# A change to a kernel

A Trainium2 kernel in raw Bass. Each change is traced through the code before it is run; then its result is given, and at the end why.

## The inputs

From the reference program:

~~~python
D_MODEL = 1024
BATCH = 1
SEQ = 256
DEPTH = 2
N_MEM = 256
EPS = 1e-6
A_WIDTH = 512
CONV_WIDTH = 3
POOL_WINDOWS = (2, 4, 8, 16)
POOL_GROUP = 128
B_WIDTH = 512
C_HEADS = 8
C_LATENT = 128
C_HEAD_DIM = 64
IDX_HEADS = 8
IDX_DIM = 64
DSA_TOPK_MAX = 256
Q_BLOCK = 128
REL_BUCKETS = 32
REL_MAX_DIST = 128
D_HEADS = 4
D_KEY = 128
D_VAL = 128
CHUNK = 64
X_HEADS = 4
X_HEAD_DIM = 256
N_KEYS = 128
N_EXPERTS = 16384
PEER_HEADS = 8
PEER_QDIM = 256
PEER_HALF = 128
PEER_TOPK = 16
PEER_BLOCK = 128
EVEN_SPLITS = (512, 512, 512, 512)
ODD_SPLITS = (1024, 128, 512, 64, 8, 512, 512, 512, 512)
EVEN_IN = 2048
ODD_IN = 3784
MIX_WIDTH = 1024
BLOCK = 128
MLA_HEADS = 8
MLA_Q_LORA = 256
MLA_KV_LORA = 128
MLA_NOPE = 64
MLA_ROPE = 32
MLA_V = 64
ROPE_BASE = 10000.0
DIL_HEADS = 8
DIL_HEAD_DIM = 64
DIL_PATTERNS = ((128, 1), (512, 4), (2048, 16))
SWA_Q_HEADS = 16
SWA_KV_HEADS = 2
SWA_HEAD_DIM = 64
SWA_WINDOW = 128
D_FF = -(-8 * D_MODEL // (3 * 256)) * 256
N_ODD = DEPTH // 2
def setup_inputs(seed=0):
    out = dict(first_inputs(seed))
    for name, value in second_inputs(seed + 1).items():
        if name != "x":
            out[name + "_2"] = value
    return out
def setup_inputs(seed=0):
    import zlib
    import numpy as np
    out = dict(_drawn_inputs(seed))
    spreads = {}
    factors = {'even_pool_scale': 2.901,
     'odd_kv_norm': 8.0,
     'odd_hg_norm': 6.684,
     'mem_norm': 5.988,
     'xattn_norm': 7.456,
     'peer_norm': 4.487,
     'e_q_norm_2': 7.498,
     'e_kv_norm_2': 4.002,
     'ffn_norm_2': 2.745,
     'o_sinks_2': 3.558}
    for name, (base, spread) in spreads.items():
        noise = np.random.default_rng([zlib.crc32(name.encode()), seed]).standard_normal(out[name].shape)
        drawn = base * np.exp(spread * noise) if base else spread * noise
        out[name] = __import__('jax').numpy.asarray(drawn.astype(out[name].dtype))
    for name, factor in factors.items():
        out[name] = (out[name] * factor).astype(out[name].dtype)
    return out
~~~

## The kernel

This version passes the check below. Parts that the changes do not touch are left out, as marked.

~~~python
from contextlib import ExitStack
import concourse.bass as bass
from concourse import mybir
import numpy as np
P = 128
T = 256
NT = T // P
D = 1024
DC = D // P
EPS = 1e-6
BLK = 1024
SLOTS = 2
# ... lines 13 to 18 left out
NEG = -1.0e30
# ... lines 20 to 23 left out
D_FF = 2816
# ... lines 25 to 43 left out
NORMS = [("mix0", DC, "mix_norm", 0), ("mem", DC, "mem_norm", 0), ("x0", DC, "xattn_norm", 0),
# ... lines 45 to 48 left out
NORM_NO = {n[0]: i for i, n in enumerate(NORMS)}
# ... lines 50 to 53 left out
def attention_items(kind):
    heads = {"x0": 4, "x1": 4, "dsa": 8, "mla": 16, "swa": 16}[kind]
# ... lines 56 to 64 left out
def plan_groups():
# ... lines 66 to 87 left out
    def keys_values(l):
# ... lines 89 to 92 left out
        for hh in range(2):
            for tt in range(NT):
                g((x + "v", hh, tt), "act")
            for kp in range(4):
                blocks.append(((x + "v", hh, kp), ("rows", x + "v", hh, kp) if kp < 3 else (x + "v", hh, NT - 1)))
# ... lines 98 to 194 left out
    for m in range(13):
        g(("mla_in", m), "act")
        blocks.append((("mla_in", m, 0), ("mla_in", m)))
# ... lines 198 to 203 left out
    for kp in range(4):
        blocks.append((("vb", kp), ("rows", "vb", kp) if kp < 3 else ("vb", NT - 1)))
# ... lines 206 to 216 left out
    att("mla", "dve")
# ... lines 218 to 231 left out
    lin("swa_in", 9, "act")
# ... lines 233 to 235 left out
    att("swa", "dve")
# ... lines 237 to 242 left out
def build_stacks(nc, x, mem, vecs, cst, w_stream, iw_w, sinks, rel_bias, c_cnt, c_neg, c_masks, c_bucket,
                 c_rope, c_dil, c_swa, out):
    groups, blocks = plan_groups()
    NO = {key: n for n, (key, _) in enumerate(groups)}
    BNO = {key: n for n, (key, _) in enumerate(blocks)}
    reader = ["dve" if r == "both" else r for _, r in groups]
# ... lines 249 to 254 left out
    bank_of, before, holder, turn = [], [], {}, 0
    for n, (key, _) in enumerate(groups):
# ... lines 257 to 263 left out
    with ExitStack() as ctx:
        def sb(name, shape, dt=F32):
            return ctx.enter_context(nc.sbuf_tensor(name, shape, dt))
        def sem(name):
            return ctx.enter_context(nc.semaphore(name))
        def stage(*wanted):
            with ExitStack() as scope:
                held = [scope.enter_context(nc.sbuf_tensor(name, [P] + list(shape), dt)) for name, shape, dt in wanted]
                return [t[tuple([slice(None)] * (len(w[1]) + 1))] for t, w in zip(held, wanted)]
        AR = 32768 - DC * T
        h = stage(("h_before", [AR], F32), ("h", [DC, T], F32))[1]
        (gates,) = stage(("gates", [N_KEYS, T], F32))
        h_back, sums = stage(("h_back", [DC, T], F32), ("sums", [NT, D], F32))
        MEM0, ATT0 = AR - 2 * DC * T, AR - 2 * DC * T - 9344
        _, memH, memL = stage(("mem_before", [MEM0], F32), ("memH", [DC, T], F32R), ("memL", [DC, T], F32R))
        _, att_L, att_P, att_PT, att_O, att_OTH, att_OTL = stage(
# ... lines 280 to 282 left out
        ev_pv, ev_u, ev_c, ev_b, ev_cu, ev_z, ev_s0, ev_s1, ev_s2, ev_s3, ev_pool, ev_cnt, ycat, poolH, poolL, \
            ycatH, ycatL, mem_raw = stage(
# ... lines 285 to 291 left out
        _, rel_bucket, rel_rows = stage(("rel_before", [MEM0 - 1024], F32), ("rel_bucket", [512], F32),
                                        ("rel_rows", [512], F32))
        x_k, x_v, x_q = stage(("x_k", [8, 256], F32), ("x_v", [2, 1024], F32), ("x_q", [8, 256], F32))
        pr_qH, pr_qL, pr_s, pr_w, pr_v, pr_i, pr_if, pr_c, pr_cw, pr_eq, pr_m, x1_k, x1_v = stage(
            ("pr_qH", [16, 256], F32R), ("pr_qL", [16, 256], F32R), ("pr_s", [2, 16, 128], F32),
            ("pr_w", [16, 128], F32), ("pr_v", [2, 16, 16], F32), ("pr_i", [2, 16, 16], F32),
            ("pr_if", [2, 16, 16], F32), ("pr_c", [8, 256], F32), ("pr_cw", [8, 256], F32), ("pr_eq", [2048], F32),
            ("pr_m", [14, 8, 16], F32), ("x1_k", [2, 256], F32), ("x1_v", [2, 512], F32))
        pr_tv, pr_px, pr_pa, pr_pb, pr_paf, pr_pbf = [pr_m[:, k] for k in range(6)]
        pr_e, pr_g, pr_i1, pr_i2 = [[pr_m[:, 6 + 2 * k], pr_m[:, 7 + 2 * k]] for k in range(4)]
        od_q, od_ckv, od_ik, od_iq, od_hq, od_hf, od_hg, od_hi, od_ckvn, od_ckvT, od_iw, od_sel, od_relb, \
            od_yH, od_yL, od_neg, od_rel, od_sc, hg_A, hg_f, hg_QL0, hg_QL1, hg_KL0, hg_KL1, hg_dq, hg_dk, \
            hg_dq1, hg_dk1, hg_mask, hg_S, hg_X = stage(
                ("od_q", [8, 256], F32), ("od_ckv", [256], F32), ("od_ik", [256], F32), ("od_iq", [4, 256], F32),
                ("od_hq", [4, 256], F32), ("od_hf", [4, 256], F32), ("od_hg", [4, 256], F32),
                ("od_hi", [2, 512], F32), ("od_ckvn", [256], F32), ("od_ckvT", [2, 128], F32),
                ("od_iw", [2, 8], F32), ("od_sel", [2, 256], F32),
                ("od_relb", [16, 256], F32), ("od_yH", [8, 256], F32R), ("od_yL", [8, 256], F32R),
                ("od_neg", [2, 256], F32), ("od_rel", [2, 256], F32), ("od_sc", [2, 256], F32),
                ("hg_A", [1024], F32), ("hg_f", [1024], F32), ("hg_QL0", [1024], F32), ("hg_QL1", [1024], F32),
                ("hg_KL0", [1024], F32), ("hg_KL1", [1024], F32), ("hg_dq", [512], F32), ("hg_dk", [512], F32),
                ("hg_dq1", [512], F32), ("hg_dk1", [512], F32),
                ("hg_mask", [8, 128], F32), ("hg_S", [8, 128], F32), ("hg_X", [4, 128], F32))
# ... lines 315 to 329 stand in the diff
        sb("arena", [P, 32768])
        (sq,) = stage(("sq", [DC, T], F32))
        (onehot,) = stage(("onehot", [16, P], F32))
        act_in, wgtH, wgtL = stage(("act_in", [4, T], F32), ("wgtH", [2, T], F32R), ("wgtL", [2, T], F32R))
        sb("shared", [P, DC * T])
        hnH, hnL = sb("hnH", [P, DC, T], F32R), sb("hnL", [P, DC, T], F32R)
        ring = sb("ring", [P, SLOTS, 2 * BLK])
        wH, wL = sb("wH", [P, NBUF, BLK], F32R), sb("wL", [P, NBUF, BLK], F32R)
        act_out = sb("act_out", [P, 2, T])
        root_sb = act_out[:, 0, :]
        vec = sb("vec", [P, NVEC])
        con = sb("con", [P, NCST])
        iww = sb("iww", [P, DC, 8])
        snk = sb("snk", [P, 16])
        rb = sb("rb", [32, 8])
        slotT = sb("slotT", [P, 3, T])
        small = sb("small", [P, 96])
        eps = small[:, 80:81]
# ... lines 348 to 366 left out
        group_done = sem("group_done")
        read_by = {"act": sem("read_by_act"), "dve": sem("read_by_dve")}
        bank_high = sem("bank_high")
        slot_in = [sem(f"slot_in{i}") for i in range(SLOTS)]
        w_high, w_low = sem("w_high"), sem("w_low")
        v_done = sem("v_done")
        values, highs = sem("values"), sem("highs")
        sq_done, hn_done, gathered = sem("sq_done"), sem("hn_done"), sem("squares_gathered")
        chain_v, chain_a = sem("chain_v"), sem("chain_a")
        x_in, mem_in, con_in, cst_in, cnt_in, odd_in_s, rb_in, ml_in, sw_in = [
            sem(n) for n in ("x_in", "mem_in", "tables_in", "small_weights_in", "cnt_in", "odd_consts_in", "relb_in", "mla_consts_in",
                             "swa_bias_in")]
        h_parked, h_back_in, kv_back_in = [sem(n) for n in ("h_parked", "h_back_in", "x1_kv_back_in")]
        kv_parked = [sem(f"x1_kv_parked{i}") for i in range(2)]
        zero_done, ev_y, pooled = sem("zero_done"), sem("ev_y"), sem("pooled")
        att_logits, att_probs = sem("att_logits"), sem("att_probs")
        tops, exps, picks = sem("tops"), sem("exps"), sem("picks")
        onehots, weighted, wgt_high, wgt_low = [sem(n) for n in ("onehots", "weighted", "wgt_high", "wgt_low")]
        u_done, u_read, g_done, g_read = [sem(n) for n in ("u_done", "u_read", "g_done", "g_read")]
        act_parked = [sem(f"act_parked{i}") for i in range(2)]
        act_back = [sem(f"act_back{i}") for i in range(4)]
        act_sums, dve_sums = sem("act_sums"), sem("dve_sums")
        bucket_in, table_out, rows_out = [sem(n) for n in ("bucket_in", "rel_table_out", "relb_rows_out")]
        lb_max, lb_exp = sem("lb_max"), sem("lb_exp")
        hg_sig, hg_ln, hg_diff, hg_exp, hg_prod = [sem(n) for n in ("hg_sig", "hg_ln", "hg_diff", "hg_exp", "hg_prod")]
# ... lines 392 to 397 stand in the diff
        def relevance(tt, hd):
            if tt:
                return (hg_QL1, hg_KL1)[hd // 4][:, hd % 4 * T:(hd % 4 + 1) * T]
            return od_rel[:, hd % 2, 0:P]
        def freed_by(b):
            return blocks[b][1]
        def last_read(b):
            key = freed_by(b)
            if key[0] == "rows":
                return NO[(*key[1:-1], 0)] - 0.5
            if key[0] == "act":
                return len(groups)
            if key[0] == "ffd":
                return NO[(f"ffn{key[1]}d", key[2])] - 0.5
            return NO[(f"peer{key[1]}slotT", NT - 1)] if key[0] == "peer" else NO[key]
        def split_high(eng, b, i=0):
            eng.wait_ge(slot_in[b // 2 % SLOTS], i * 16 + 16 * (b // 4 + 1))
            if b >= NBUF:
# ... lines 416 to 420 left out
                elif key[0] == "rows":
# ... lines 422 to 426 left out
            eng.activation(wH[:, b % NBUF, :], raw(b), ACT.Copy).then_inc(w_high, 1)
# ... lines 428 to 446 left out
        def read_of(eng, key):
            n = NO[key]
            feed(eng, n)
            eng.wait_ge(read_by[reader[n]], rank[n])
# ... lines 451 to 455 left out
        for kind in ("x0", "dsa", "x1", "mla", "swa"):
# ... lines 457 to 462 left out
        ATT_SCALE = {"x0": 1.0, "x1": 1.0, "dsa": 128 ** -0.5, "swa": 64 ** -0.5}
        def att_scale(kind, hd):
            if kind == "mla":
                return 96 ** -0.5 if hd < 8 else 64 ** -0.5
            return ATT_SCALE[kind]
        def att_bias(kind, hd, tt):
            if kind == "dsa":
                return od_relb[:, tt * 8 + hd, :]
            if kind == "mla":
                return ml_neg[:, tt, :] if hd < 8 else ml_dil[:, (hd - 8) * 2 + tt, :]
            return sw_bias[:, hd * 2 + tt, :]
        ATT_V = {"x0": 256, "x1": 256, "dsa": 128, "mla": 64, "swa": 64}
# ... lines 475 to 487 left out
        def _(sp):
# ... lines 489 to 505 left out
        def _(pool):
            pool.dma_start(mem_raw, mem).then_inc(mem_in, 16)
            pool.dma_start(rel_bucket[0:32], c_bucket).then_inc(bucket_in, 16)
            for dst, src in ((iww[:, :, :], iw_w), (snk[:, :], sinks),
                             (rb[:, :], rel_bias)):
                pool.dma_start(dst, src).then_inc(cst_in, 16)
# ... lines 512 to 515 left out
            def park(l):
                pool.wait_ge(read_by["dve"], rank[NO[(f"x{l}o", DC - 1)]])
# ... lines 518 to 545 left out
            added(pool, "peer0")
            pool.dma_start(od_neg, c_neg).then_inc(odd_in_s, 16)
            pool.dma_start(hg_mask, c_masks).then_inc(odd_in_s, 16)
            pool.memset(hg_S, 0.0).then_inc(zero_done, 1)
            pool.memset(hg_KL0, 0.0).then_inc(zero_done, 1)
            pool.memset(hg_QL1, 0.0).then_inc(zero_done, 1)
            pool.memset(hg_KL1, 1.0).then_inc(zero_done, 1)
            pool.wait_ge(zero_done, 6)
            pool.memset(hg_KL1.rearrange("p (a b) -> p a b", b=P)[:, :, 0:1], 0.0).then_inc(zero_done, 1)
            pool.memset(hg_QL0, 0.0).then_inc(zero_done, 1)
            pool.wait_ge(group_done, NO[("iw", NT - 1)] + 1)
            pool.wait_ge(rows_out, 16)
            for tt in range(NT):
                src = bass.AP(tensor=relb_dram.tensor, offset=T - 1 - tt * P, ap=[[8 * 512 - 1, P], [512, 8], [1, T]])
                pool.dma_start(od_relb[:, tt * 8:(tt + 1) * 8, :], src).then_inc(rb_in, 16)
            pool.wait_ge(group_done, NO[("dsa", "OT", NT - 1, 1)] + 1)
            for buf in kv_parked:
                pool.wait_ge(buf, 16 * 6)
            pool.dma_start(x_k, x1k_dram).then_inc(kv_back_in, 16)
# ... lines 565 to 575 stand in the diff
                if i >= DEEP:
                    probs_done(pool, "swa", i - DEEP)
                span = att_span("swa", tt)
                pool.tensor_copy(att_L[:, i % DEEP, span:span + 1], snk[:, hd:hd + 1]).then_inc(sink_set, 1)
        @block.tensor
        def _(pe):
            at = [0]
            stands = [0]
            def bank(key):
                n = NO[key]
                assert n == at[0], (key, n, at[0])
                at[0] += 1
                reused(n)
                return psum[bank_of[n]]
            def reused(n):
                if before[n] is not None:
                    pe.wait_ge(read_by[reader[before[n]]], rank[before[n]])
            def w(key):
# ... lines 594 to 598 left out
            def product(dst, left, right, start, stop):
                (lh, ll), (rh, rl) = left, right
                pe.matmul(dst, lh, rh, start=start, stop=False, skip_group_check=True)
                pe.matmul(dst, lh, rl, start=False, stop=False, skip_group_check=True)
                return pe.matmul(dst, ll, rh, start=False, stop=stop, skip_group_check=True)
# ... lines 604 to 623 left out
            def lin(name, ms, src, nk=DC, per=1, width=P, rows=T, first=None, ready=None):
# ... lines 625 to 658 left out
            def spin(turns):
# ... lines 660 to 662 left out
                for _ in range(turns):
                    pe.matmul(psum[bank_of[n]][:, :], wH[:, b % NBUF, 0:P], wH[:, b % NBUF, 0:512], start=True, stop=True)
            def attention(kind, q_of, k_of, v_of):
                items = attention_items(kind)
                base = att_base[kind]
                hv = ATT_V[kind]
                for i in range(len(items) + ATT_LAG_O):
                    if i < len(items):
                        hd, tt = items[i]
                        span = att_span(kind, tt)
                        ps = bank((kind, "S", i))
                        qs, ks = q_of(hd), k_of(hd)
                        for c in range(len(qs)):
                            last = pe.matmul(ps[:, 0:span], qs[c][:, tt * P:(tt + 1) * P], ks[c][:, 0:span],
                                             start=(c == 0), stop=(c == len(qs) - 1))
                        last.then_inc(group_done, 1)
                    if i == ATT_LAG_PT:
                        spin(10)
                    j = i - ATT_LAG_PT
                    if 0 <= j < len(items):
                        hd, tt = items[j]
                        ps = bank((kind, "PT", j))
                        probs_done(pe, kind, j)
                        for s in range(att_span(kind, tt) // P):
                            last = pe.transpose(ps[:, s * P:(s + 1) * P], att_P[:, j % DEEP, s * P:(s + 1) * P], ident)
                        last.then_inc(group_done, 1)
                    j = i - ATT_LAG_O
                    if 0 <= j < len(items):
                        hd, tt = items[j]
                        ps = bank((kind, "O", j))
                        read_of(pe, (kind, "PT", j))
                        ns = att_span(kind, tt) // P
                        for s in range(ns):
                            last = pe.matmul(ps[:, 0:hv], att_PT[:, j % DEEP, s * P:(s + 1) * P], v_of(hd, s),
                                             start=(s == 0), stop=(s == ns - 1))
                        last.then_inc(group_done, 1)
                read_of(pe, (kind, "O", len(items) - 1))
                for tt in range(NT):
                    for half in range(2):
                        ps = bank((kind, "OT", tt, half))
                        for c in range(4):
                            cc = half * 4 + c
                            last = pe.transpose(ps[:, c * P:(c + 1) * P], att_O[:, tt, cc * P:(cc + 1) * P], ident)
                        last.then_inc(group_done, 1)
# ... lines 707 to 713 left out
            def cross(l):
# ... lines 715 to 725 left out
                attention(x, lambda hd: [x_q[:, 2 * hd + c, :] for c in range(2)],
# ... lines 727 to 730 left out
            def peer(l):
# ... lines 732 to 750 left out
                def evacuated(b):
                    pe.wait_ge(read_by[reader[held[b]]], rank[held[b]])
# ... lines 753 to 955 left out
            attention("dsa", lambda hd: [od_q[:, hd, :]], lambda hd: [od_ckvn], lambda hd, s: od_ckvT[:, s, :])
# ... lines 957 to 972 left out
            lin("mla_in", range(3), hn, first=lambda k: normed("mix2", k))
            for m in range(3, 13):
                lin("mla_in", [m], hn, width=96 if m in n96 else P)
# ... lines 976 to 981 left out
            for b in range(4):
                for e in range(2):
                    for s in range(2):
                        ps = bank(("uq", 2 * b + e, s))
                        blk = w(("uq", b))
                        for k in range(2):
                            o = ((e * 2 + s) * 2 + k) * 96
                            last = product(ps[0:96, 0:T], both(blk, FULL, slice(o, o + 96)),
                                           both((ml_nH, ml_nL), FULL, k), k == 0, k == 1)
                        last.then_inc(group_done, 1)
            for hd in range(8):
                ps = bank(("uk", hd))
                product(ps[0:96, 0:T], both(w(("uk",)), FULL, slice(hd * 96, (hd + 1) * 96)),
                        both((ml_nH, ml_nL), FULL, 2), True, True).then_inc(group_done, 1)
            for tt in range(NT):
                ps = bank(("va", tt))
                product(ps[:, :], both((ml_nH, ml_nL), FULL, 2, slice(tt * P, (tt + 1) * P)),
                        both(w(("va",)), FULL, slice(0, 512)), True, True).then_inc(group_done, 1)
# ... lines 1000 to 1009 stand in the diff
            ffn(0)
            rms("mix3")
            lin("swa_in", range(9), hn, first=lambda k: normed("mix3", k))
# ... lines 1013 to 1020 stand in the diff
            ffn(1)
            rms("final2")
            assert at[0] == len(groups)
        @block.scalar
        def _(act):
            links, reads, splits = [0], [0], [0]
            fed[id(act)] = [0, split_high, lambda b: True]
            def link(ins):
                links[0] += 1
                ins.then_inc(chain_a, 1)
                act.wait_ge(chain_a, links[0])
            def take(key):
                assert reader[NO[key]] == "act" and rank[NO[key]] == reads[0] + 1, key
                reads[0] += 1
                return filled(act, key)
            def root(key, n, dst=root_sb, cols=T):
                if key[0] == "norm" and key[1] not in ("mem", "x0"):
                    assert rank[NO[key]] == reads[0] + 1, key
# ... lines 1039 to 1041 left out
                else:
                    ps = take(key)
                act.activation(dst, ps[:, 0:cols], ACT.Sqrt, bias=eps,
                               scale=1.0 / n).then_inc(read_by["act"], 1)
            def high(dst, src, key=None):
# ... lines 1047 to 1051 left out
                act.activation(dst, src, ACT.Copy).then_inc(highs, 1)
            def high_of(key, dst, scale=1.0, src=lambda ps: ps[:, 0:T]):
                ps = filled(act, key)
                act.activation(dst, src(ps), ACT.Copy, scale=scale).then_inc(bank_high, 1)
# ... lines 1056 to 1061 left out
                        act.wait_ge(mem_in, 16)
                    elif name == "mix0":
                        act.wait_ge(x_in, 16)
                    elif name == "mix2":
                        act.wait_ge(hn_done, DC * NORM_NO["final"] + c + 1)
                    else:
                        adds = {"final": "peer1", "final2": "ffn1"}.get(name)
                        order = list(ADDS)
                        added(act, adds or order[order.index(name) - 1], c)
                    if i and c == 0 and name != "mix2":
                        act.wait_ge(hn_done, DC * i)
                    act.activation(sq[:, c, :], src[:, c, :], ACT.Square).then_inc(sq_done, 1)
                root(("norm", name), D)
                if name not in ("final", "final2"):
                    for c in range(DC):
                        high((memH if name == "mem" else hnH)[:, c, :], sq[:, c, :])
                        if c == 1:
                            feed(act, NO[("norm", name)] + 1)
# ... lines 1080 to 1085 stand in the diff
                act.activation(small[:, 82:83], eps, ACT.Exp)
                for i in range(len(items) + ATT_LAG_O):
                    if i < len(items):
                        hd, tt = items[i]
                        span = att_span(kind, tt)
                        b = base + i
                        if kind in ("x0", "x1"):
                            ps = take((kind, "S", i))
                        feed(act, NO[(kind, "S", i)])
                        if kind in ("mla", "swa"):
                            read_of(act, (kind, "S", i))
                        else:
                            act.wait_ge(att_logits, b + 1)
                        if i >= DEEP:
                            act.wait_ge(group_done, NO[(kind, "PT", i - DEEP)] + 1)
                        if i >= 8:
                            read_of(act, (kind, "O", i - 8))
                        nmax, total = small[:, i % 8:i % 8 + 1], small[:, 8 + i % 8:9 + i % 8]
                        if kind in ("x0", "x1"):
                            act.activation(att_P[:, i % DEEP, 0:span], ps[:, 0:span], ACT.Exp, bias=nmax,
                                           accum_out=total).then_inc(read_by["act"], 1)
                        else:
                            ext = span + (1 if kind == "swa" else 0)
                            if kind == "swa":
                                act.wait_ge(sink_set, i + 1)
                            act.activation(att_P[:, i % DEEP, 0:ext], att_L[:, i % DEEP, 0:ext], ACT.Exp, bias=nmax,
                                           scale=-1.0, accum_out=total).then_inc(att_probs, 1)
                    j = i - ATT_LAG_PT
                    if 0 <= j < len(items):
                        hd, tt = items[j]
                        span = att_span(kind, tt)
                        ps = take((kind, "PT", j))
                        if j >= DEEP:
                            act.wait_ge(group_done, NO[(kind, "O", j - DEEP)] + 1)
                        act.activation(att_PT[:, j % DEEP, 0:span], ps[:, 0:span], ACT.Copy).then_inc(read_by["act"], 1)
                for tt in range(NT):
                    for half in range(2):
                        high_of((kind, "OT", tt, half), att_OTH[:, half * 4:half * 4 + 4, tt * P:(tt + 1) * P],
                                src=lambda ps: ps[:, :].rearrange("p (a b) -> p a b", a=4))
            def cross(l):
                x = f"x{l}"
                if l == 0:
                    for m in range(8):
                        copy((x + "k", m), x_k[:, m, :])
                    squares(x)
                    for hh in range(2):
                        for tt in range(NT):
                            copy((x + "v", hh, tt), x_v[:, tt, hh * 512:(hh + 1) * 512], cols=512)
                else:
                    squares(x)
                for m in range(8):
                    copy((x + "q", m), x_q[:, m, :], scale=X_SCALE)
                attention(x)
            def peer(l):
                p = f"peer{l}"
                squares(p)
                for b in range(2):
                    for m in PEER_MS[b]:
                        high_of((p + "q", m), pr_q[0][:, m, :])
                    for tt in range(NT):
                        for f in range(2):
                            copy((p + "s", tt, b, f),
                                 pr_s[:, tt, 8 * b + 4 * f:8 * b + 4 * f + 4, :].rearrange("p a b -> p (a b)"), cols=512)
                if l == 0:
                    for m in range(8):
                        if m >= 2:
                            act.wait_ge(kv_parked[m % 2], 16 * (m // 2))
                        copy(("x1k", m), x1_k[:, m % 2, :])
                    for hh in range(2):
                        for tt in range(NT):
                            if hh:
                                act.wait_ge(kv_parked[tt], 16 * 5)
                            copy(("x1v", hh, tt), x1_v[:, tt, :], cols=512)
# ... lines 1159 to 1171 left out
                def gated(i, j):
                    act.wait_ge(g_done, i * 4 + (l * T // 4 + j + 1))
                    act.activation(gates[:, :, bass.ds(i * 16 + 4 * j, 4)],
                                   psacc[j][:, :].rearrange("p (t n) -> p n t", t=4), ACT.Copy).then_inc(g_read, 1)
# ... lines 1176 to 1179 left out
                def weights_high(i, c):
# ... lines 1181 to 1183 left out
                    act.activation(wgtH[:, c % 2, :].unsqueeze(1), gates[:, bass.ds(i * 4 + c, 1), :],
                                   ACT.Copy).then_inc(wgt_high, 1)
# ... lines 1186 to 1197 left out
                for tt in range(NT):
                    ps = take((p + "slotT", tt))
                    act.activation(slotT[:, :, tt * P:(tt + 1) * P], ps[:, 0:3 * P].rearrange("p (a b) -> p a b", a=3),
                                   ACT.Copy).then_inc(read_by["act"], 1)
# ... lines 1202 to 1204 left out
                for buf in kv_parked:
                    act.wait_ge(buf, 16 * 6)
# ... lines 1207 to 1235 left out
                for half in range(2):
                    act.activation(sums[:, 0, half * 512:(half + 1) * 512], psacc[half][:, :],
                                   ACT.Copy).then_inc(act_sums, 1)
            def ffn(l):
                f = f"ffn{l}"
                squares(f)
                for m in range(FC):
                    ps = take((f + "gu", m, 0))
                    if m >= 2:
                        read_of(act, (f + "gu", m - 2, 1))
                    act.activation(ff_s[:, m % 2, :], ps[:, 0:T], ACT.Silu).then_inc(read_by["act"], 1)
# ... lines 1247 to 1254 left out
            ps = take(("relb",))
            act.activation(rel_rows[0:8], ps[0:8, :], ACT.Copy).then_inc(read_by["act"], 1)
            for m in range(16):
                dst = ev_pv[:, m, 16:272] if m < 4 else (ev_u, ev_c, ev_b)[(m - 4) % 3][:, (m - 4) // 3, :]
                copy(("even_in", m), dst)
# ... lines 1260 to 1272 left out
            def odd_in(*ms):
                for m in ms:
                    copy(("odd_in", m), od[m])
# ... lines 1276 to 1282 left out
            def scores(tt):
                if tt:
                    act.wait_ge(group_done, NO[("level", LEVELS[-1], 1)] + 1)
                for hd in range(8):
                    ps = take(("is", tt, hd))
                    if tt == 0 and hd >= 2:
                        act.wait_ge(rel_used, hd - 1)
                    act.activation(relevance(tt, hd), ps[:, 0:(tt + 1) * P], ACT.Relu,
                                   scale=64 ** -0.5).then_inc(read_by["act"], 1)
            odd_in(CKV)
            act.wait_ge(read_by["act"], reads[0])
# ... lines 1294 to 1296 left out
            act.wait_ge(read_by["act"], reads[0])
# ... lines 1298 to 1302 left out
            copy(("ckvT",), od_ckvT.rearrange("p a b -> p (a b)"))
# ... lines 1304 to 1310 left out
            copy(("hi", 0), od_hi[:, 0, :], cols=512)
            decays(32, 64)
            copy(("hi", 1), od_hi[:, 1, :], cols=512)
# ... lines 1314 to 1318 left out
            act.wait_ge(read_by["act"], reads[0])
            act.activation(od_hg, od_hg, ACT.Silu).then_inc(silu_s, 1)
            odd_in(0, 1)
            copy(("level256",), hg_X.rearrange("p a b -> p (a b)"), cols=512)
            scores(0)
            odd_in(2)
            scores(1)
            for hd in range(4):
                copy(("ho", hd), hg_o[:, hd, :])
            act.wait_ge(read_by["act"], reads[0])
            act.activation(sq[:, 0:4, :], hg_o, ACT.Square).then_inc(ho_sq_s, 1)
            odd_in(3)
            root(("ho_sq",), 128, small[:, 48:56], 8)
            odd_in(4, 5, 6, 7)
            for half in range(2):
                high(od_yH[:, 4 + 2 * half:6 + 2 * half, :], hg_o[:, 2 * half:2 * half + 2, :],
                     ("ho_root", half))
            attention("dsa")
            for j in range(4):
                high_of(("yc", j), od_yH[:, j, :])
            cross(1)
            peer(1)
# ... lines 1341 to 1349 stand in the diff
                        act.activation(sq[:, c, :], src, ACT.Square).then_inc(cq_sq_s, 1)
                if m == 6:
                    root(("cq_sq",), 256)
                if m == 8:
                    act.wait_ge(values, splits[0] + 2)
                    root(("ckv2_sq",), 128)
                    for c in range(3):
                        high(ml_nH[:, c, :], ml_nf[:, c, :])
            for tt in range(NT):
                copy(("vb", tt), ml_vB[:, tt, :], cols=512)
            for hd in range(8):
                copy(("uk", hd), ml_k[0:64, hd, :], rows=64)
            for tt in range(NT):
                copy(("va", tt), ml_vA[:, tt, :], cols=512)
# ... lines 1364 to 1371 stand in the diff
            ffn(1)
            squares("final2")
            assert reads[0] == seen["act"]
        @block.vector
        def _(dve):
            links, reads, splits = [0], [0], [0]
            fed[id(dve)] = [0, split_low, lambda b: not any(b in r for r in pools)]
            def link(ins):
                links[0] += 1
                ins.then_inc(chain_v, 1)
                dve.wait_ge(chain_v, links[0])
            def take(key):
                assert reader[NO[key]] == "dve" and rank[NO[key]] == reads[0] + 1, key
                reads[0] += 1
                return filled(dve, key)
            def root(key, dst=root_sb):
                read_of(dve, key)
                link(dve.reciprocal(dst, dst))
            def low(dst, src, part):
                splits[0] += 1
                dve.wait_ge(highs, splits[0])
                return dve.tensor_tensor(dst, src, part.bitcast(F32), ALU.subtract)
            def low_of(key, dst, part, src=lambda ps: ps[:, 0:T]):
                ps = take(key)
                dve.wait_ge(bank_high, both_no[key] + 1)
                dve.tensor_tensor(dst, src(ps), part.bitcast(F32), ALU.subtract).then_inc(read_by["dve"], 1)
            def rms(name):
                _, _, gain, col = NORMS[NORM_NO[name]]
                src = mem_raw if name == "mem" else h
                dst = h if name == "final" else sq
# ... lines 1402 to 1406 left out
                dve.wait_ge(read_by["act"], rank[n])
                link(dve.reciprocal(root_sb, root_sb))
                for c in range(DC + 1):
                    if c == 3:
                        feed(dve, n + 1)
                    if c < DC:
                        dve.scalar_tensor_tensor(dst[:, c, :], src[:, c, :], V(gain, col + c), root_sb,
# ... lines 1414 to 1424 left out
            def add(name, nxt):
                for m in range(DC):
                    ps = take((ADDS[name], m))
                    dve.tensor_tensor(h[:, m, :], h[:, m, :], ps[:, 0:T], ALU.add).then_inc(read_by["dve"], 1)
                    gather(nxt, m - 1)
            def attention(kind):
# ... lines 1431 to 1433 left out
                for i in range(len(items) + ATT_LAG_O):
                    if i < len(items):
# ... lines 1436 to 1445 left out
                        else:
                            ps = take((kind, "S", i))
# ... lines 1448 to 1450 left out
                            if kind == "dsa":
                                dve.scalar_tensor_tensor(L[:, 0:span], ps[:, 0:span], scale, bias, ALU.mult,
                                                         ALU.add).then_inc(read_by["dve"], 1)
                                dve.wait_ge(read_by["dve"], reads[0])
                                logits, bias, turned = L[:, 0:span], od_sel[:, tt, 0:span], -1.0
                            if kind == "swa":
# ... lines 1457 to 1460 left out
                            else:
                                last.then_inc(read_by["dve"], 1)
                    j = i - ATT_LAG_O
                    if 0 <= j < len(items):
# ... lines 1465 to 1468 left out
                        ps = take((kind, "O", j))
                        dve.tensor_scalar(att_O[:, tt, hd * hv:(hd + 1) * hv], ps[:, 0:hv], inv, None,
                                          ALU.mult).then_inc(read_by["dve"], 1)
# ... lines 1472 to 1476 left out
            def peer(l):
# ... lines 1478 to 1507 left out
                for tt in range(NT):
# ... lines 1509 to 1525 left out
                    for s, (pos, dst) in enumerate(((pr_paf, pr_i1[tt]), (pr_pbf, pr_i2[tt]))):
                        link(dve.tensor_tensor(eq, spread(pos, 3, KTOP), ranks, ALU.is_equal))
                        link(dve.tensor_tensor(eq, eq, spread(ix[:, :, s, :], 2, KTOP), ALU.mult))
                        link(dve.tensor_reduce(dst, eq, AX.X, ALU.add))
# ... lines 1530 to 1539 left out
                def rows(i, j):
# ... lines 1541 to 1557 left out
                for j in range(4):
                    rows(0, j)
                    split_low(dve, b0 + POOLED + j)
                with dve.Fori(1, T // 16) as i:
                    for j in range(4):
                        rows(i, j)
# ... lines 1564 to 1589 left out
                for c in range(DC):
                    ps = take((p + "turned", c))
                    dve.tensor_tensor(h[:, c, :], h_back[:, c, :], ps[:, 0:T], ALU.add).then_inc(read_by["dve"], 1)
                    gather("final" if l else "mix1", c - 1)
            def cross(l):
# ... lines 1595 to 1598 left out
                attention(x)
                add(x, f"peer{l}")
            def ffn(l):
                f = f"ffn{l}"
                rms(f)
                for m in range(FC):
                    read_of(dve, (f + "gu", m, 0))
                    ps = take((f + "gu", m, 1))
                    if m >= 2:
                        dve.wait_ge(ff_low, l * FC + m - 1)
                    dve.tensor_tensor(ff_f[:, m % 2, :], ff_s[:, m % 2, :], ps[:, 0:T],
                                      ALU.mult).then_inc(read_by["dve"], 1)
# ... lines 1611 to 1631 left out
            for k in range(4):
                s = 1 << k
                lo = 2 * s - 1
                link(dve.tensor_tensor(ev_sum[k][:, k:4, lo:272], prev[:, k:4, lo:272], prev[:, k:4, lo - s:272 - s],
# ... lines 1636 to 1656 left out
            for j in range(4):
                ps = take(("pool", j))
                dve.wait_ge(bank_high, both_no[("pool", j)] + 1)
                dve.scalar_tensor_tensor(ycatL[:, 4 + j, :], ps[:, 0:T], V("even_pool_scale", j),
                                         ycatH[:, 4 + j, :].bitcast(F32), ALU.mult,
                                         ALU.subtract).then_inc(read_by["dve"], 1)
# ... lines 1663 to 1684 left out
            def halves(buf, odd, s):
                return buf.rearrange("p (n o s) -> p n o s", o=2, s=s)[:, :, odd, :]
# ... lines 1687 to 1714 left out
            def keep(lv):
                li = LEVELS.index(lv)
                mask = spread(hg_mask[:, li, :].bitcast(U32), 1, 4)
                for half in range(2):
                    ps = take(("level", lv, half))
                    dve.copy_predicated(hg_S[:, half * 4:half * 4 + 4, :], mask,
                                        ps[:, :].rearrange("p (a b) -> p a b", a=4)).then_inc(read_by["dve"], 1)
                dve.wait_ge(read_by["dve"], reads[0])
# ... lines 1723 to 1731 left out
            for tt in range(NT):
                ps = take(("iw", tt))
                dve.tensor_scalar(od_iw[:, tt, :], ps[:, 0:8], 8 ** -0.5, None, ALU.mult).then_inc(read_by["dve"], 1)
# ... lines 1735 to 1786 left out
            for half in range(2):
                ps = take(("ho_root", half))
                two = hg_o[:, 2 * half:2 * half + 2, :]
                dve.tensor_tensor(two, two, ps[:, :].rearrange("p (a b) -> p a b", a=2),
                                  ALU.mult).then_inc(read_by["dve"], 1)
# ... lines 1792 to 1795 left out
            attention("dsa")
# ... lines 1797 to 1804 left out
            read_of(dve, ("mla_in", 4))
            r = slice(64, 96)
            dve.tensor_tensor(ml_t[r, 0, :], ml_kr[r, 0, :], ml_rope[r, 0, :], ALU.mult)
            link(dve.tensor_tensor(ml_t[r, 1, :], ml_kr[r, 1, :], ml_rope[r, 1, :], ALU.mult))
            link(dve.tensor_tensor(ml_k[r, :, :], spread(ml_t[r, 0, :], 1, 8), spread(ml_t[r, 1, :], 1, 8), ALU.add))
            root(("cq_sq",))
            for c in range(2):
                dve.scalar_tensor_tensor(ml_nf[:, c, :], ml_cq[:, c, :], V("e_q_norm_2", c), root_sb,
                                         ALU.mult, ALU.mult).then_inc(values, 1)
            root(("ckv2_sq",))
            dve.scalar_tensor_tensor(ml_nf[:, 2, :], ml_ckv, V("e_kv_norm_2", 0), root_sb, ALU.mult,
                                     ALU.mult).then_inc(values, 1)
            for c in range(3):
                low(ml_nL[:, c, :], ml_nf[:, c, :], ml_nH[:, c, :]).then_inc(mla_n, 1)
            r = slice(0, 96)
            for hd in range(8):
                for s in range(2):
                    ps = take(("uq", hd, s))
                    dve.tensor_tensor(ml_t[r, s, :], ps[r, 0:T], ml_rope[r, s, :], ALU.mult).then_inc(read_by["dve"], 1)
                dve.wait_ge(read_by["dve"], reads[0])
                dve.tensor_tensor(ml_q[r, hd, :], ml_t[r, 0, :], ml_t[r, 1, :], ALU.add).then_inc(mla_qk, 1)
                dve.wait_ge(mla_qk, hd + 1)
            attention("mla")
# ... lines 1828 to 1832 left out
            attention("swa")
# ... lines 1834 to 1837 left out
def _tables():
# ... lines 1839 to 1869 left out
    swa = np.stack([np.where(near[:, tt], -8 * sl * dist[:, tt], 8 * NEG) for sl in slopes for tt in range(NT)],
                   1).astype(f)
    return dict(cst=cst, c_cnt=cnt, c_neg=neg, c_masks=masks, c_bucket=onehot, c_rope=rope, c_dil=dil, c_swa=swa)
def _weight_stream(a):
# ... lines 1874 to 1878 left out
    even, odd, mla = a["even_w_in"][0], a["odd_w_in"][0], a["e_w_in_2"][0]
# ... lines 1880 to 1884 left out
    kr = mla[:, 384:416]
    zeros = np.zeros((D, 64), np.float32)
    mla_cols = [mla[:, 0:128], mla[:, 128:256], mla[:, 256:384], np.concatenate([zeros, kr], 1),
                np.concatenate([zeros, kr[:, 16:32], kr[:, 0:16]], 1)]
    mla_cols += [mla[:, 416 + m * P:416 + (m + 1) * P] for m in range(8)]
# ... lines 1890 to 1893 left out
    for n, (key, _) in enumerate(blocks):
# ... lines 1895 to 1931 left out
        elif name == "mla_in":
            b = cut(mla_cols[m], slice(None))
        elif name == "vb":
            b = cut(mla[m * 256:(m + 1) * 256, 1440:1952], slice(None))
# ... lines 1936 to 1952 left out
        elif name in ("ffn0d", "ffn1d"):
            rows = slice(key[2] * 1024, min((key[2] + 1) * 1024, D_FF))
            b = cut(a["f_w_down_2"][int(name[3])][rows], slice(m * P, (m + 1) * P))
        elif name == "swa_in":
# ... lines 1957 to 1969 left out
def kernel(**inputs):
# ... lines 1971 to 1980 left out
    arrays["vecs"] = np.concatenate([columns(a[name]) for name, _ in VECS], 1)
# ... lines 1982 to 1996 left out
~~~

## The check

Each version is built for the chip and then run in the instruction-level simulator with its race detector on. The run must end, and the outputs must be finite and agree with the reference within bounds. A version can fail by a data race, a semaphore race, a deadlock, NaN or inf, wrong values, a read of memory that it has not written, or a refusal by the build. The simulator fills memory that was never written with NaN and refuses most reads of bytes that still belong to an earlier tile.

## Change 1, to the kernel above

~~~diff
--- before.py
+++ after.py
@@ -315,15 +315,16 @@
         hg_QL, hg_KL, hg_k = [hg_QL0, hg_QL1], [hg_KL0, hg_KL1], od_hf
         hg_dqs, hg_dks = [hg_dq, hg_dq1], [hg_dk, hg_dk1]
         hg_o = hg_A.rearrange("p (a b) -> p a b", a=4)
-        ml_cq, ml_ckv, ml_kr, ml_qB, ml_kB, ml_vB, ml_nH, ml_nL, ml_q, ml_k, ml_vA, ml_rope, ml_t, ml_neg, \
+        ml_cq, ml_ckv, ml_kr, ml_qB, ml_vB, ml_nH, ml_nL, ml_q, ml_k, ml_vA, ml_rope, ml_t, ml_neg, \
             ml_dil, ml_nf = stage(
                 ("ml_cq", [2, 256], F32), ("ml_ckv", [256], F32), ("ml_kr", [2, 256], F32), ("ml_qB", [4, 256], F32),
-                ("ml_kB", [4, 256], F32), ("ml_vB", [2, 512], F32),
+                ("ml_vB", [2, 512], F32),
                 ("ml_nH", [3, 256], F32R), ("ml_nL", [3, 256], F32R), ("ml_q", [8, 256], F32),
                 ("ml_k", [8, 256], F32), ("ml_vA", [2, 512], F32), ("ml_rope", [2, 256], F32),
                 ("ml_t", [2, 256], F32), ("ml_neg", [2, 256], F32), ("ml_dil", [16, 256], F32),
                 ("ml_nf", [3, 256], F32))
-        sw_q, sw_k, sw_v, sw_bias = stage(("sw_q", [8, 256], F32), ("sw_k", [256], F32), ("sw_v", [2, 128], F32),
+        _, ml_kB = stage(("ml_before", [MEM0], F32), ("ml_kB", [2, 4, 256], F32))
+        sw_q, sw_k, sw_v, sw_bias = stage(("sw_q", [8, 256], F32), ("sw_k", [2, 256], F32), ("sw_v", [2, 128], F32),
                                           ("sw_bias", [32, 256], F32))
         ff_s, ff_f, ff_aH, ff_aL = stage(("ff_s", [2, 256], F32), ("ff_f", [2, 256], F32),
                                          ("ff_aH", [FC, 256], F32R), ("ff_aL", [FC, 256], F32R))
@@ -392,6 +393,7 @@
         ho_sq_s, silu_s, hg_y, ho_spread = sem("ho_squares"), sem("hg_silu"), sem("hg_y"), sem("ho_roots_spread")
         ckv_sq_s, ckvn_s, rel_used = sem("ckv_sq"), sem("ckvn"), sem("rel_used")
         cq_sq_s, mla_n, mla_qk, ff_low = sem("cq_sq"), sem("mla_normed"), sem("mla_qk"), sem("ff_low")
+        zero_rows = sem("zero_rows")
         sinks_turned = sem("sinks_turned")
         eps_set, sink_set = sem("eps_set"), sem("sink_set")
         out_done, ffd_done, rows_done = sem("out_done"), sem("ffn_down_block_done"), sem("row_block_done")
@@ -565,11 +567,20 @@
             pool.dma_start(x_v, x1v_dram).then_inc(kv_back_in, 16)
             park(1)
             added(pool, "peer1")
+            pool.memset(ml_kB[64:128, 0], 0.0).then_inc(zero_rows, 1)
+            pool.memset(ml_kB[0:64, 1], 0.0).then_inc(zero_rows, 1)
+            pool.wait_ge(zero_rows, 1)
+            pool.memset(ml_q[96:128], 0.0).then_inc(zero_rows, 1)
+            pool.wait_ge(zero_rows, 3)
+            pool.memset(ml_k[96:128], 0.0).then_inc(zero_rows, 1)
             pool.dma_start(ml_neg, c_neg).then_inc(ml_in, 16)
             pool.dma_start(ml_rope, c_rope).then_inc(ml_in, 16)
             pool.dma_start(ml_dil, c_dil).then_inc(ml_in, 16)
             added(pool, "ffn0")
+            pool.memset(sw_k[64:128, 0], 0.0).then_inc(zero_rows, 1)
+            pool.memset(sw_k[0:64, 1], 0.0).then_inc(zero_rows, 1)
             pool.dma_start(sw_bias, c_swa).then_inc(sw_in, 16)
+            pool.wait_ge(zero_rows, 6)
             pool.wait_ge(sinks_turned, 1)
             read_of(pool, ("mla", "OT", NT - 1, 1))
             for i, (hd, tt) in enumerate(attention_items("swa")):
@@ -1000,10 +1011,9 @@
             read_of(pe, ("va", 1))
             spin(6)
             pe.wait_ge(mla_qk, 8)
-            def half_rows(buf, c, lo):
-                return buf[64 * lo:64 * lo + 64, c, :]
-            attention("mla", lambda hd: [ml_q[0:96, hd, :]] if hd < 8 else [half_rows(ml_qB, (hd - 8) // 2, hd % 2)],
-                      lambda hd: [ml_k[0:96, hd, :]] if hd < 8 else [half_rows(ml_kB, (hd - 8) // 2, hd % 2)],
+            pe.wait_ge(zero_rows, 4)
+            attention("mla", lambda hd: [ml_q[:, hd, :]] if hd < 8 else [ml_qB[:, (hd - 8) // 2, :]],
+                      lambda hd: [ml_k[:, hd, :]] if hd < 8 else [ml_kB[:, hd % 2, (hd - 8) // 2, :]],
                       lambda hd, s: (ml_vA if hd < 8 else ml_vB)[:, s, (hd % 8) * 64:(hd % 8 + 1) * 64])
             read_of(pe, ("mla", "OT", NT - 1, 1))
             lin("e_out", range(8), (att_OTH, att_OTL))
@@ -1013,8 +1023,8 @@
             token_major([("sv", tt) for tt in range(NT)], [("sv",)], hn, cols=128)
             spin(6)
             read_of(pe, ("sv", 1))
-            attention("swa", lambda hd: [half_rows(sw_q, hd % 8, hd // 8)],
-                      lambda hd: [sw_k[64 * (hd // 8):64 * (hd // 8) + 64, :]],
+            pe.wait_ge(zero_rows, 6)
+            attention("swa", lambda hd: [sw_q[:, hd % 8, :]], lambda hd: [sw_k[:, hd // 8, :]],
                       lambda hd, s: sw_v[:, s, (hd // 8) * 64:(hd // 8 + 1) * 64])
             read_of(pe, ("swa", "OT", NT - 1, 1))
             lin("o_out", range(8), (att_OTH, att_OTL))
@@ -1080,6 +1090,10 @@
             def copy(key, dst, rows=P, cols=T, scale=1.0):
                 ps = take(key)
                 act.activation(dst, ps[0:rows, 0:cols], ACT.Copy, scale=scale).then_inc(read_by["act"], 1)
+            def copy_halves(key, dst):
+                ps = take(key)
+                act.activation(dst[0:64, 0], ps[0:64, 0:T], ACT.Copy)
+                act.activation(dst[64:128, 1], ps[64:128, 0:T], ACT.Copy).then_inc(read_by["act"], 1)
             def attention(kind):
                 items = attention_items(kind)
                 base = att_base[kind]
@@ -1341,9 +1355,12 @@
             squares("final")
             squares("mix2")
             ml = [ml_cq[:, 0, :], ml_cq[:, 1, :], ml_ckv, ml_kr[0:96, 0, :], ml_kr[0:96, 1, :]] + [
-                b[:, m, :] for b in (ml_qB, ml_kB) for m in range(4)]
+                ml_qB[:, m, :] for m in range(4)]
             for m in range(13):
-                copy(("mla_in", m), ml[m], rows=96 if m in (3, 4) else P)
+                if m < 9:
+                    copy(("mla_in", m), ml[m], rows=96 if m in (3, 4) else P)
+                else:
+                    copy_halves(("mla_in", m), ml_kB[:, :, m - 9, :])
                 if m == 2:
                     act.wait_ge(read_by["act"], reads[0])
                     for c, src in enumerate((ml_cq[:, 0, :], ml_cq[:, 1, :], ml_ckv)):
@@ -1364,8 +1381,9 @@
             attention("mla")
             ffn(0)
             squares("mix3")
-            for m in range(9):
-                copy(("swa_in", m), sw_q[:, m, :] if m < 8 else sw_k)
+            for m in range(8):
+                copy(("swa_in", m), sw_q[:, m, :])
+            copy_halves(("swa_in", 8), sw_k)
             for tt in range(NT):
                 copy(("sv", tt), sw_v[:, tt, :], cols=P)
             attention("swa")
~~~

### Trace

1. The hunks in order.
   - Stage: `ml_kB` leaves the `ml_` stage and becomes `[2, 4, 256]` behind `ml_before` of `MEM0` words. `sw_k` grows to `[2, 256]`.
   - New semaphore `zero_rows`.
   - Pool: six memsets on `ml_kB`, `ml_q`, `ml_k` and `sw_k`, with waits at 1, 3 and 6.
   - PE, mla: `half_rows` goes, a wait for 4 comes in, and operands span all 128 partitions.
   - PE, swa: a wait for 6, full-height operands, `sw_k[:, hd // 8, :]`.
   - Act: new `copy_halves`, used for `mla_in` 9 to 12 and `swa_in` 8.

2. Where does `ml_kB` land? `stage` closes its scope at once, so each stage opened before `sb("arena", [P, 32768])` starts at the base that it later claims. AR = 32768 - 2048 = 30720 and MEM0 = 30720 - 4096 = 26624. `ml_kB` has 2048 words, at 26624..28672, exactly the place of `memH`. `h` starts at 30720, clear of it. ATT0 = 17280, which leaves the attention stage 9344 words up to 26624. Its own sizes are left out, but x0 attention runs while `memH` still has to serve the x1 keys, so it cannot spill over that line. The place is free if `memH` and the other overlays are dead.

3. Are they dead? The `od_` and `hg_` buffers reach about word 29200 and belong to the odd block, before cross 1 and peer 1. The x1 keys and values are taken in `peer(0)`, so `memH` is finished there. `gates` covers the whole arena in peer 1. Pool issues the memsets after `added(pool, "peer1")`, hence after the `h[:, c, :], h_back..., ps` adds of `peer1turned`, which follow the sums made from those gates. The body of `added` is left out; the `ml_neg`, `ml_rope` and `ml_dil` loads, also inside `gates`, rest on it too. No reader of the older contents remains in the printed lines.

4. The shifted `ml_` stage: cq 0..512, ckv to 768, kr to 1280, qB to 2304, vB to 3328, nH to 4096, nL to 4864, q to 6912, k to 8960, vA to 9984, rope to 10496, t to 11008, neg to 11520, dil to 15616, nf to 16384. That ends below ATT0 = 17280. `h_back` and `sums` occupy 0..4096, last read before or at the peer1 adds. The first act writes follow matmuls on the mix2 norm, which follows `final`, which follows those adds. The shift opens no overlap among live tiles.

5. `sw_`: q 0..2048, k 2048..2560, v to 2816, bias to 11008. `sw_k` now lies over the tail of `ml_qB`, the start of `ml_vB`, and `ff_aH` (1024..6656). The memsets come after `added(pool, "ffn0")`, that is, after the down-projections have read `ff_aH` and after mla attention. `ffn(1)` reuses the space only after swa. That overlay closes.

6. Semaphore counts: two `ml_kB` memsets make 1 and 2, `ml_q` makes 3, `ml_k` makes 4, the `sw_k` pair 5 and 6. PE waits for 4 before mla and 6 before swa. Could `wait_ge(zero_rows, 1)`, with two increments in flight, be met by the second one? All increments come from Pool's one queue, in sequence. The Trainium skill warns that the eight cores do not hold each other back between consecutive Pool instructions, but an instruction completes only when all eight have signalled. The passing `sink_set` chain likewise has Act wait for each of several unfenced Pool increments. The memsets write disjoint bytes. PE's 4 is the total of everything issued so far, since 5 sits behind `added(pool, "ffn0")`, which itself needs mla.

7. Can those waits lock up? Pool reaches 4 with only `added(pool, "peer1")` ahead, which does not need mla attention. Reaching 6 needs ffn0, which PE performs before its wait for 6. Pool's own waits for 1, 3 and 6 are on increments already issued. No cycle forms.

8. First writers for mla, hd < 8. `ml_q` rows 0..95 come from the DVE add with `mla_qk`, rows 96..127 from Pool. `ml_k` rows 0..63 come from the `uk` copies, 64..95 from the DVE rope add, 96..127 from Pool. PE's `read_of(pe, ("va", 1))` follows the act copies, and `mla_qk` 8 follows the DVE add to `ml_k` earlier on that engine. The 32 added rows contribute zero times zero.

9. mla, hd = 8, 9, 15. hd 8 reads qB chunk 0 and `ml_kB[:, 0, 0, :]`, with rows 64..127 zero. hd 9 reads chunk 0 and half 1, rows 0..63 zero. hd 15 reads chunk 3, half 1. `copy_halves` for m = 9 writes `dst[0:64, 0]` and `dst[64:128, 1]` of `ml_kB[:, :, 0, :]`; m = 12 takes index 3. Pool clears exactly the complementary quarters over all four chunks. Each of the 128 rows has one writer, and the product equals the old half-row product.

10. swa, hd = 0, 7, 8, 15. Query chunk is hd % 8 = 0, 7, 0, 7, and key half 0, 0, 1, 1. The old read took rows 64·(hd // 8) of the same chunk; the zero half of `sw_k` now removes the other head. `sw_q` is copied over all 128 rows. The values agree.

11. `copy_halves` gives a semaphore only to its second activation. Could PE reuse the bank, or read the first half, too early? The Trainium skill's tensor-engine page makes ScalarE strict FIFO, and both instructions are on that engine with the increment on the later one. `take` counts one read and there is one increment, so `reads[0]` and the ranks stay aligned. Partition starts 0, 64 and 96 with 64, 64 and 32 rows lie on quadrant edges, input and output starts match, and the bank is one fp32 read of 256 columns. Pool touches SBUF only.

12. Leftover names: the printed uses of `half_rows` were the mla and swa calls, both rewritten. The `ml` list now has 2 + 1 + 2 + 4 = 9 entries, and `m < 9` guards it. The arena total does not grow.

13. The riskiest new access is PE's full-height read of `ml_kB` in the old `memH` place. It is closed by `pe.wait_ge(zero_rows, 4)` together with `added(pool, "peer1")` and `read_of(pe, ("va", 1))`. The remaining doubt is the unpaired first activation in `copy_halves` and the omitted helper bodies. The forecast is a pass.

Verdict before the run: it passes the check (chance of passing: 86 in 100).

### Result

The version passed the check. It also gave the right result on a Trainium2 chip.

## Why change 1 passed

A near version read memory that it had not written, or went out of bounds:

~~~text
RuntimeError: Attempt to read data for sbuf tensor ml_dil (id: 103) accessed memory that's potentially conflicting with
  - att_L (line 271, 
~~~

From that version to this one:

~~~diff
--- before.py
+++ after.py
@@ -316,12 +316,13 @@
         hg_dqs, hg_dks = [hg_dq, hg_dq1], [hg_dk, hg_dk1]
         hg_o = hg_A.rearrange("p (a b) -> p a b", a=4)
-        ml_cq, ml_ckv, ml_kr, ml_qB, ml_kB, ml_vB, ml_nH, ml_nL, ml_q, ml_k, ml_vA, ml_rope, ml_t, ml_neg, \
+        ml_cq, ml_ckv, ml_kr, ml_qB, ml_vB, ml_nH, ml_nL, ml_q, ml_k, ml_vA, ml_rope, ml_t, ml_neg, \
             ml_dil, ml_nf = stage(
                 ("ml_cq", [2, 256], F32), ("ml_ckv", [256], F32), ("ml_kr", [2, 256], F32), ("ml_qB", [4, 256], F32),
-                ("ml_kB", [2, 4, 256], F32), ("ml_vB", [2, 512], F32),
+                ("ml_vB", [2, 512], F32),
                 ("ml_nH", [3, 256], F32R), ("ml_nL", [3, 256], F32R), ("ml_q", [8, 256], F32),
                 ("ml_k", [8, 256], F32), ("ml_vA", [2, 512], F32), ("ml_rope", [2, 256], F32),
                 ("ml_t", [2, 256], F32), ("ml_neg", [2, 256], F32), ("ml_dil", [16, 256], F32),
                 ("ml_nf", [3, 256], F32))
+        _, ml_kB = stage(("ml_before", [MEM0], F32), ("ml_kB", [2, 4, 256], F32))
         sw_q, sw_k, sw_v, sw_bias = stage(("sw_q", [8, 256], F32), ("sw_k", [2, 256], F32), ("sw_v", [2, 128], F32),
                                           ("sw_bias", [32, 256], F32))
@@ -580,4 +581,5 @@
             pool.memset(sw_k[0:64, 1], 0.0).then_inc(zero_rows, 1)
             pool.dma_start(sw_bias, c_swa).then_inc(sw_in, 16)
+            pool.wait_ge(zero_rows, 6)
             pool.wait_ge(sinks_turned, 1)
             read_of(pool, ("mla", "OT", NT - 1, 1))
~~~

The weak point was space. `ml_dil` is read as the bias of heads 8 to 15 in mla attention, while `att_L` is in use. ATT0 = 30720 - 4096 - 9344 = 17280 words. With `("ml_kB", [2, 4, 256], F32)` inside the `ml_` stage, `ml_dil` would occupy 13568 to 17664. Its last 384 words, half of slice 14 and all of slice 15 (the bias of hd 15), would then lie under `att_L`. The near version's message names this pair: a read of `ml_dil` conflicting with `att_L`.

The line that keeps it right is `_, ml_kB = stage(("ml_before", [MEM0], F32), ("ml_kB", [2, 4, 256], F32))`. With it `ml_dil` ends at 15616 and the stage at 16384, while `ml_kB` takes 26624 to 28672, over the old `memH`. In the passing kernel the smaller `ml_kB` left `ml_dil` ending at 16640. Only `ml_nf` crossed 17280 there, and it is consumed before attention.

The rule is in the code: overlaid stages share bytes, so bytes of a tile that are still to be read must not be written through another tile. The message confirms it. The near version also lacked the last `pool.wait_ge(zero_rows, 6)`. Its message says nothing of that line, and its effect alone is not run.

The trace in hindsight. The forecast was right. Steps 2 and 4 decided it: `ml_kB` at 26624 to 28672, and the `ml_` stage ending at 16384, below 17280. Step 4 gave `ml_dil` its end at 15616 but did not single out its life beside `att_L`; the near version shows that this is the overlap that fails. Step 2 inferred the attention stage's extent, and steps 3 and 5 rested on the left-out body of `added`. The result settles those, and step 13's doubt about the first activation in `copy_halves`: the race detector raised nothing and the chip run was right.

To carry over. When a tile in a hand-overlaid stage grows, recompute the end of every later tile and compare it with the start of any stage live at the same time. Bytes of a tile that are still to be read while that stage is live, such as a bias's, must not be written through it; bytes already consumed may be.
